# A change to a kernel

A Trainium2 kernel in Tile. Each change is traced through the code before it is run; then its result is given, and at the end why.

## The inputs

From the reference program:

~~~python
D_MODEL = 1024
BATCH = 1
SEQ = 512
DEPTH = 1
DEC_BATCH = 1
DEC_SEQ = 64
PAST_LEN = 512
CHUNK = 64
HEAD_DIM = 64
A_HEADS = 8
B_HEADS = 8
IDX_HEADS = 4
IDX_DIM = 64
TOPK_MAX = 256
ROPE_THETA = 500000.0
ROT_DIM = HEAD_DIM // 4
Q_BLOCK = 128
N_GROUPS = 4
EXPERTS_PER_GROUP = 8
N_EXPERTS = N_GROUPS * EXPERTS_PER_GROUP
TOP_K_EXPERTS = 2
D_EXPERT = 256
N_BRANCHES = 2
RMS_EPS = 1e-6
A_WIDTH = A_HEADS * HEAD_DIM
B_WIDTH = B_HEADS * HEAD_DIM
IN_WIDTH = 3 * A_WIDTH + IDX_HEADS * IDX_DIM + IDX_DIM + IDX_HEADS + 3 * B_WIDTH + N_BRANCHES * D_MODEL
kernel_name = 'hybrid_dsa_stickbreak_hmoe_stream_step'
_drawn_inputs = setup_inputs
def setup_inputs(seed: int = 0) -> dict:
    key = jax.random.key(seed)
    ks = jax.random.split(key, 26)
    def nrm(k, shape, scale=1.0):
        return jax.random.normal(k, shape, jnp.float32) * scale
    return {
        'x_prompt': nrm(ks[0], (BATCH, SEQ, D_MODEL)),
        'x_sample': nrm(ks[1], (DEC_BATCH, DEC_SEQ, D_MODEL)),
        'cache_a_k': nrm(ks[2], (DEPTH, DEC_BATCH, PAST_LEN, A_HEADS, HEAD_DIM)),
        'cache_a_v': nrm(ks[3], (DEPTH, DEC_BATCH, PAST_LEN, A_HEADS, HEAD_DIM)),
        'cache_a_kidx': nrm(ks[4], (DEPTH, DEC_BATCH, PAST_LEN, IDX_DIM)),
        'cache_b_k': nrm(ks[5], (DEPTH, DEC_BATCH, PAST_LEN, B_HEADS, HEAD_DIM)),
        'cache_b_v': nrm(ks[6], (DEPTH, DEC_BATCH, PAST_LEN, B_HEADS, HEAD_DIM)),
        'c_prompt': nrm(ks[7], (BATCH, D_MODEL)),
        'c_sample': nrm(ks[8], (DEC_BATCH, D_MODEL)),
        'w_ada': nrm(ks[9], (DEPTH, D_MODEL, 6 * D_MODEL), 0.5 * D_MODEL ** -0.5),
        'b_ada': nrm(ks[10], (DEPTH, 6 * D_MODEL), 0.02),
        'norm1_g': 1.0 + nrm(ks[11], (DEPTH, D_MODEL), 0.02),
        'w_in': nrm(ks[12], (DEPTH, D_MODEL, IN_WIDTH), D_MODEL ** -0.5),
        'qnorm_g': 1.0 + nrm(ks[13], (DEPTH, HEAD_DIM), 0.02),
        'knorm_g': 1.0 + nrm(ks[14], (DEPTH, HEAD_DIM), 0.02),
        'w_up_a': nrm(ks[15], (DEPTH, A_WIDTH, D_MODEL), A_WIDTH ** -0.5),
        'w_up_b': nrm(ks[16], (DEPTH, B_WIDTH, D_MODEL), B_WIDTH ** -0.5),
        'w_out': nrm(ks[17], (DEPTH, D_MODEL, D_MODEL), D_MODEL ** -0.5),
        'norm2_g': 1.0 + nrm(ks[18], (DEPTH, D_MODEL), 0.02),
        'w_rg': nrm(ks[19], (DEPTH, D_MODEL, N_GROUPS), D_MODEL ** -0.5),
        'b_rg': nrm(ks[20], (DEPTH, N_GROUPS), 0.01),
        'w_re': nrm(ks[21], (DEPTH, D_MODEL, N_EXPERTS), D_MODEL ** -0.5),
        'b_re': nrm(ks[22], (DEPTH, N_EXPERTS), 0.01),
        'w_e_gate': nrm(ks[23], (DEPTH, N_EXPERTS, D_MODEL, D_EXPERT), D_MODEL ** -0.5),
        'w_e_up': nrm(ks[24], (DEPTH, N_EXPERTS, D_MODEL, D_EXPERT), D_MODEL ** -0.5),
        'w_e_down': nrm(ks[25], (DEPTH, N_EXPERTS, D_EXPERT, D_MODEL), D_EXPERT ** -0.5),
    }
def setup_inputs(seed=0):
    import zlib
    import numpy as np
    out = dict(_drawn_inputs(seed))
    spreads = {}
    factors = {'cache_a_k': 2.903,
     'cache_a_kidx': 2.841,
     'cache_b_k': 8.0,
     'cache_b_v': 3.18,
     'norm1_g': 2.896,
     'qnorm_g': 8.0,
     'knorm_g': 2.926,
     'norm2_g': 5.411,
     'b_rg': 8.0,
     'b_re': 8.0}
    for name, (base, spread) in spreads.items():
        noise = np.random.default_rng([zlib.crc32(name.encode()), seed]).standard_normal(out[name].shape)
        drawn = base * np.exp(spread * noise) if base else spread * noise
        out[name] = jnp.asarray(drawn.astype(out[name].dtype))
    for name, factor in factors.items():
        out[name] = (out[name] * factor).astype(out[name].dtype)
    return out
~~~

## The kernel

This version passes the check below. Parts that the changes do not touch are left out, as marked.

~~~python
from contextlib import ExitStack
import numpy as np
import concourse.bass as bass
import concourse.tile as tile
from concourse import mybir
from concourse._compat import with_exitstack
F32 = mybir.dt.float32
F32R = mybir.dt.float32r
BF = mybir.dt.bfloat16
I32 = mybir.dt.int32
AF = mybir.ActivationFunctionType
ALU = mybir.AluOpType
# ... lines 13 to 20 left out
NT = 5
EPS = 1e-6
KD = 8
# ... lines 24 to 40 left out
def body(ctx, tc, I, O):
# ... lines 42 to 49 left out
    ps = ctx.enter_context(tc.tile_pool(name="ps", bufs=1, space=PSUM))
# ... lines 51 to 53 left out
    mm_ps, s_ps, tp_ps, av_ps = bank("mm", 2), bank("s", 3), bank("tp", 2), bank("av", 1)
# ... lines 55 to 81 left out
    w8 = ctx.enter_context(tc.tile_pool(name="w8", bufs=1, side="right"))
    V_cm, Vp = open_pool(name="V", bufs=1, side="right")
    wada = I["w_ada"][0].rearrange("(k p) n -> p k n", p=128)
# ... lines 85 to 94 left out
    hT = hTp.tile([128, KD, 1216], F32R, name="hT")
# ... lines 96 to 99 left out
    def load_x(t):
        r = rows(t)
        xt[t] = xp.tile([128, D], F32, name="x", tag="x", bufs=4)
        sp.dma_start(xt[t][:r], I["x_prompt"][0, t * 128:t * 128 + r] if t < 4 else I["x_sample"][0])
# ... lines 104 to 126 left out
        w = wa0[hf, k] = xp.tile([128, 2, 512], F32, name="wa0", tag="raw", bufs=8)
        sp.dma_start(w, wada[:, k, 0:2048].rearrange("p (v n) -> p v n", v=2)[:, :, hf * 512:(hf + 1) * 512])
    ada = {}
    def ada_part(hf, k):
        if k == 0:
            ada[hf] = av_ps("ada0")
        w, p = wa0[hf, k], ada[hf]
        for j in range(4):
            pe.matmul(p[32 * j:32 * j + 32, 0:256], cl[:, k].rearrange("p g r -> p (g r)"),
                      w[:, j // 2, (j % 2) * 256:(j % 2) * 256 + 256], start=(k == 0), stop=(k == KD - 1))
    def ada_last(hf):
        p = ada[hf]
        m = xp.tile([128, 256], F32, name="m0", tag="m0", bufs=1)
        dve.tensor_copy(m, p[:, 0:256])
        tpm = tp_ps("tpm")
        for b in range(2):
            pe.transpose(tpm[:, b * 128:(b + 1) * 128], m[:, b * 128:(b + 1) * 128], ident)
        for g in range(2):
            dve.tensor_add(mod1[:, g, :, hf * 4:hf * 4 + 4].rearrange("p v (j b) -> p v j b", j=2),
                           tpm[:, 0:256].rearrange("p (b v j r) -> p v j b r", b=2, v=2, j=2)[:, :, :, :, 16 * g],
                           prT[:, 0:16].rearrange("p (v h j b) -> p v h j b", v=2, h=2, j=2)[:, :, hf])
            dve.scalar_tensor_tensor(s1[:, g, hf * 4:hf * 4 + 4], mod1[:, g, 1, hf * 4:hf * 4 + 4], 1.0,
                                     prT[:, 48 + hf * 4:52 + hf * 4], op0=ALU.add, op1=ALU.mult)
    rope = hTp.tile([128, NT, 32], F32, name="rope")
    trib = hTp.tile([128, 192], BF, name="trib")
    trib_f = xp.tile([128, 192], F32, name="trib_f", tag="modrow", bufs=1)
    gq = hTp.tile([128, 2, 64], F32, name="gq")
    def load_weights(src, n, pool_=None, tag="raw", bufs=2):
        raw = (pool_ or w8).tile([128, src.shape[0] // 128, n], F32, name="raw", tag=tag, bufs=bufs)
        sp.dma_start(raw, src.rearrange("(k p) n -> p k n", p=128))
        return raw
    def weight_tiles(n, pool_=None, tags=("whi", "wlo"), bufs=2, kk=KD):
        return [(pool_ or w8).tile([128, kk, n], F32R, name=nm, tag=tag, bufs=bufs)
                for nm, tag in zip(("whi", "wlo"), tags)]
    def split_loaded(raw, hi, lo, a, eng):
        act.copy(hi[:, a:a + 2], raw[:, a:a + 2])
        eng.tensor_tensor(lo[:, a:a + 2], raw[:, a:a + 2], hi[:, a:a + 2].bitcast(F32), op=ALU.subtract)
    def split_weights(src, n, eng=dve):
# ... lines 165 to 171 stand in the diff
            a, b = lhs_hi(k), lhs_lo(k)
            pe.matmul(p[:, :n], a, hi[:, k, :], start=(k == 0), stop=False)
            pe.matmul(p[:, :n], a, lo[:, k, :], start=False, stop=False)
            pe.matmul(p[:, :n], b, hi[:, k, :], start=False, stop=(k == KD - 1))
    hn = {}
    def norm_in(k, eng):
        h = hn[k] = hTp.tile([128, NTOK], F32, name="h", tag="sg", bufs=4)
        for g, a, b in ((0, 0, 512), (1, 512, 576)):
            eng.tensor_scalar(h[:, a:b], xnT[:, k, a:b], s1[:, g, k:k + 1], mod1[:, g, 0, k:k + 1],
                              op0=ALU.mult, op1=ALU.add)
    def norm_hi(k):
        for g, a, b in ((0, 0, 512), (1, 512, 576)):
            act.activation(hT[:, k, a:b], xnT[:, k, a:b], AF.Identity, scale=s1[:, g, k:k + 1],
                           bias=mod1[:, g, 0, k:k + 1])
    def norm_lo(k):
        dve.tensor_sub(hT[:, k, LP:LP + 576], hn[k], hT[:, k, 0:576].bitcast(F32))
        pool.tensor_copy(hT[:, k, LS:LS + 64], hT[:, k, LP + 512:LP + 576].bitcast(F32))
    first_rows = {}
    def index_part(t, hi, lo, ks):
        p = first_rows[t] if t in first_rows else (mm_ps if t in (4, 0) else s_ps)("pj")
        first_rows[t] = p
        if t < 4:
            three(p, 324, lambda k: hT[:, k, HP + t * 128:HP + t * 128 + 128],
                  lambda k: hT[:, k, LP + t * 128:LP + t * 128 + 128], hi, lo, ks)
        else:
            for k in range(*ks):
                pe.matmul(p[:, :324], hT[:, k, HS:HS + 128], hi[:, k, :], start=(k == 0), stop=False)
                pe.matmul(p[:, :324], hT[:, k, HS:HS + 128], lo[:, k, :], start=False, stop=(k == KD - 1))
    with tc.manual_schedule(engines=ENG):
        load_x(0)
        sp.dma_start(ident, I["c_ident"])
        load_x(1)
        sp.dma_start(csil[0:8], I["c_prompt"].rearrange("o (k p) -> (o k) p", p=128))
        sp.dma_start(csil[8:16], I["c_sample"].rearrange("o (k p) -> (o k) p", p=128))
        load_x(2)
        sp.dma_start(prow[0:48], I["b_ada"].rearrange("o (k p) -> (o k) p", p=128))
        sp.dma_start(prow[48:56], I["norm1_g"].rearrange("o (k p) -> (o k) p", p=128))
        sp.dma_start(prow[56:64], I["norm2_g"].rearrange("o (k p) -> (o k) p", p=128))
# ... lines 210 to 215 left out
        hi, lo = wqk = weight_tiles(324, Vp, ("v", "v", "v"), 3)
        raw = load_weights(I["w_in"][0][:, CQI:CQI + 324], 324, Vp, "v", 3)
# ... lines 218 to 248 left out
        sp.dma_start(rope[:, 0:4, :], I["c_rope"][0:512].rearrange("(t p) c -> p t c", p=128))
        sp.dma_start(rope[0:64, 4, :], I["c_rope"][512:576])
        sp.dma_start(gq[:, 0, :], I["qnorm_g"].to_broadcast([128, 64]))
        sp.dma_start(gq[:, 1, :], I["knorm_g"].to_broadcast([128, 64]))
        sp.dma_start(trib_f, I["c_causal"])
# ... lines 254 to 261 left out
        split_loaded(raw, hi, lo, 0, dve)
        norm_hi(2)
        norm_lo(2)
        split_loaded(raw, hi, lo, 2, dve)
        norm_hi(3)
        norm_lo(3)
        split_loaded(raw, hi, lo, 4, pool)
        split_loaded(raw, hi, lo, 6, pool)
        ada_part(1, 0)
        for k in range(4):
            for t in (0, 1, 2, 3, 4):
                index_part(t, hi, lo, (k, k + 1))
                if k == 3 and t == 1:
                    ada_last(1)
                    for kk in (4, 6):
                        norm_in(kk, dve)
                    for kk in (5, 7):
                        norm_in(kk, pool)
                    for kk in range(4, 8):
                        norm_hi(kk)
                        norm_lo(kk)
            for kk in ((1, 2), (3, 4), (5, 6, 7), ())[k]:
                ada_part(1, kk)
        for k in range(4, 7):
            for t in range(5):
                index_part(t, hi, lo, (k, k + 1))
        dve.tensor_scalar(trib, trib_f, -1.0e9, None, op0=ALU.mult)
    x_cm.__exit__(None, None, None)
    w_in = I["w_in"][0]
    fillers = []
    def stacked_sum(p, n):
        u = work.tile([64, 324], F32, name="vsum", tag="vsum")
        act.copy(u[:, :n], p[64:128, :n])
        dve.tensor_add(u[:, :n], p[0:64, :n], u[:, :n])
        return u[:, :n]
    def stacked(p, n, lhs, hi, lo):
        for k in range(KD):
            pe.matmul(p[:, :n], lhs(k), hi[:, k, :], start=(k == 0), stop=False)
            pe.matmul(p[:, :n], lhs(k), lo[:, k, :], start=False, stop=(k == KD - 1))
        return stacked_sum(p, n)
    def steps(g, n=999):
        for _ in range(n):
            if next(g, "end") == "end":
                return
    pending = []
    def advance():
        for g in list(pending):
            if next(g, True):
                pending.remove(g)
    def flush():
        while pending:
            advance()
# ... lines 314 to 320 stand in the diff
        for t in (4, 0, 1, 2, 3):
            p = banks[t % 2]("pj")
            for k in range(KD):
                if t < 4:
                    three(p, 256, lambda k: hT[:, k, HP + t * 128:HP + t * 128 + 128],
                          lambda k: hT[:, k, LP + t * 128:LP + t * 128 + 128], hi, lo, (k, k + 1))
                else:
                    pe.matmul(p[:, :256], hT[:, k, HS:HS + 128], hi[:, k, :], start=(k == 0), stop=False)
                    pe.matmul(p[:, :256], hT[:, k, HS:HS + 128], lo[:, k, :], start=False, stop=(k == KD - 1))
                if k < KD - 1:
                    yield
            pending.append(handler(t, p[:, :256] if t < 4 else stacked_sum(p, 256)))
            advance()
            yield
    def project(c0, n, handler, order=(4, 0, 1, 2, 3), w=None, banks=(mm_ps, mm_ps)):
        hi, lo = w or split_weights(w_in[:, c0:c0 + n], n, pool)
        for _ in range(3):
            if fillers:
                fillers.pop(0)()
        for t in order:
            p = banks[t % 2]("pj")
            if t < 4:
                three(p, n, lambda k: hT[:, k, HP + t * 128:HP + t * 128 + 128],
                      lambda k: hT[:, k, LP + t * 128:LP + t * 128 + 128], hi, lo)
                pending.append(handler(t, p[:, :n]))
            else:
                pending.append(handler(t, stacked(p, n, lambda k: hT[:, k, HS:HS + 128], hi, lo)))
            advance()
    def three_T(p, hi, lo, cs, a, b, ks=(0, KD)):
        for k in range(*ks):
            pe.matmul(p[:, :b - a], hi[:, k, cs], hT[:, k, a:b], start=(k == 0), stop=False)
            pe.matmul(p[:, :b - a], lo[:, k, cs], hT[:, k, a:b], start=False, stop=False)
            pe.matmul(p[:, :b - a], hi[:, k, cs], hT[:, k, LP + a:LP + b], start=False, stop=(k == KD - 1))
    def project_T(w, n, dst, dst_s):
        hi, lo = w
        for _ in range(4):
            if fillers:
                fillers.pop(0)()
        for cc in range(n // 128):
            for a, b in ((0, 256), (256, 576)):
                p = mm_ps("pj")
                three_T(p, hi, lo, slice(cc * 128, cc * 128 + 128), a, b)
# ... lines 363 to 366 left out
                advance()
    def do_rope(dst, src, t, nh, eng=dve):
# ... lines 369 to 372 left out
        eng.tensor_tensor(a[:r, :nh], src[:, :, 0:16], tab[:, :, 0:16].to_broadcast([r, nh, 16]), op=ALU.mult)
        turned_ = src[:, :, 0:16].rearrange("p h (i c) -> p h i c", i=2)[:, :, ::-1]
        eng.tensor_tensor(b[:r, :nh].rearrange("p h (i c) -> p h i c", i=2), turned_,
                          tab[:, :, 16:32].rearrange("p o (i c) -> p o i c", i=2).to_broadcast([r, nh, 2, 8]), op=ALU.mult)
        eng.tensor_tensor(dst[:, :, 0:16], a[:r, :nh], b[:r, :nh], op=ALU.add)
# ... lines 378 to 383 left out
        tp = tp_ps("tpq")
# ... lines 385 to 396 left out
    def normed_handler(c, gi, out, dst_p, dst_s, both=True):
        def f(t, p):
            r = rows(t)
            if t % 2 or not both:
                y = work.tile([128, 4, 64], F32, name="yn", tag="yh", bufs=3)
            else:
                y = Wp.tile([128, 4, 64], F32, name="yn", tag="wb", bufs=3)
            src = p[:r].rearrange("p (h d) -> p h d", h=4)
            sq = Tp.tile([128, 4, 64], F32, name="sqh", tag="sqh", bufs=2)
            act.activation(sq[:r], src, AF.Square)
            dve.tensor_mul(y[:r], src, gq[:r, gi, None, :].to_broadcast([r, 4, 64]))
            ss = small.tile([128, 4], F32, name="ssh", tag="ssh")
            dve.reduce_sum(ss[:r], sq[:r], axis=AX.X)
            rs = rstd_of(ss[:r], 4, 1.0 / 64, "rsh")
            yield
            dve.tensor_mul(y[:r], y[:r], rs[:, :, None].to_broadcast([r, 4, 64]))
            do_rope(y[:r], y[:r], t, 4, pool)
            yf = y.rearrange("p h d -> p (h d)")
            if out:
                sp.dma_start(out_rows(out, t, c * 256, 256), yf[:r])
            yield
            yield
            if t < 4:
                to_T(yf, t, c if gi else None, dst_p[:, 2 * c:2 * c + 2, ..., t * 128:t * 128 + 128])
            else:
                to_T(yf, t, c, dst_s[:, 2 * c:2 * c + 2])
        return f
# ... lines 424 to 447 left out
    def qk_tiles():
        return (Tp.tile([128, 4, 2, SEQ], F32R, name="qT", tag="qT"), Tp.tile([128, 4, DEC], F32, name="qS", tag="qS"),
                Tp.tile([128, 4, SEQ], F32, name="kT", tag="kT"), Tp.tile([128, 4, DEC], F32, name="kN", tag="kN"))
    def cache_load(src):
        raw = w8.tile([128, 4, 512], F32, name="craw", tag="raw", bufs=2)
        sp.dma_start(raw, src.rearrange("o b (c p) h d -> p (o b c) (h d)", p=128))
        return raw
    def cache_pair(raw, pr):
        tp = tp_ps("tpc")
        for c in range(4):
            pe.transpose(tp[:, c * 128:(c + 1) * 128], raw[:, c, pr * 128:(pr + 1) * 128], ident)
        kc = Tp.tile([128, 512], F32, name="kc", tag="kc", bufs=2)
        act.copy(kc, tp)
        return kc
    def key_rounded(hh, kT, c, j):
        a, b = 64 * j, 64 - 64 * j
        dve.tensor_copy(hh[a:a + 64], kT[a:a + 64, c])
        dve.tensor_copy(hh[b:b + 64], hh[a:a + 64].bitcast(F32))
    def key_rest(lo, hh, kT, c):
        for j in range(2):
            a = 64 * j
            dve.tensor_sub(lo[a:a + 64], kT[a:a + 64, c], hh[j][a:a + 64].bitcast(F32))
    def keys_in_sg(kT, c, hh):
        while len(hh) < 3:
            x = hTp.tile([128, SEQ], F32R, name="kx", tag="sg", bufs=4)
            if len(hh) < 2:
                key_rounded(x, kT, c, len(hh))
            else:
                key_rest(x, hh, kT, c)
            hh.append(x)
            yield
    def keys_in_raw(kT, c, hh):
        ex = w8.tile([128, 2048], F32R, name="kx", tag="raw", bufs=2)
        hh += [ex[:, 512 * i:512 * i + 512] for i in range(3)]
        for j in range(2):
            key_rounded(hh[j], kT, c, j)
            yield
        key_rest(hh[2], hh, kT, c)
# ... lines 486 to 490 left out
        acc[t] = hTp.tile([128, NTOK], F32, name=f"acc{t}", tag="sg", bufs=4)[:, :nk]
# ... lines 492 to 496 left out
    for j in range(2):
        sp.dma_start(kir[:, :, j, :], I["cache_a_kidx"].rearrange("o b (c p) d -> p (o b c) d", p=128))
# ... lines 499 to 524 left out
        tp = tp_ps("tpi")
        pe.transpose(tp[:, 0:r], kk[:r].rearrange("p h d -> p (h d)"), ident[:r, :r])
        key_halves(kiT[:, :, t * 128:t * 128 + 128] if t < 4 else kiS[:, :, 512:576], tp[:, 0:r])
        tp = tp_ps("tpq")
# ... lines 529 to 531 left out
    def scores(t):
        r = rows(t)
        nk = (t + 1) * 128 if t < 4 else 576
        for h in range(4):
            rel = Xp.tile([128, 576], F32, name="rel", tag="rel", bufs=2)
            parts = ((0, 512), (512, 576)) if t == 4 else ((0, nk),)
            for a, b in parts:
                s = s_ps("sidx")
# ... lines 540 to 562 left out
    for t in (4, 0, 1, 2, 3):
        p = first_rows[t][:, :324]
        index_part(t, *wqk, (7, KD))
        pending.append(qk_handler(t, p if t < 4 else stacked_sum(p, 324)))
        advance()
# ... lines 568 to 571 left out
    with tc.high_priority(offset=-1000000):
# ... lines 573 to 575 left out
    def ada_filler(i, k):
        def f():
            if k == 0:
                ada_p[i] = s_ps("adas")
# ... lines 580 to 583 left out
    def ada_finish(i, p):
        m = ada_rows(p, Wp)
        br = Wp.tile([128, 512], F32, name="brow", tag="brow", bufs=1)
        for j in range(4):
            sp.dma_start(br[32 * j:32 * j + 32, :],
                         I["b_ada"][:, 2048 * (i + 1) + 512 * j:2048 * (i + 1) + 512 * (j + 1)].to_broadcast([32, 512]))
        dve.tensor_add(m, m, br)
        if i == 1:
            g2row = Wp.tile([64, 512], F32, name="g2row", tag="brow", bufs=1)
            for j in range(2):
                sp.dma_start(g2row[32 * j:32 * j + 32, :],
                             I["norm2_g"][:, 512 * j:512 * (j + 1)].to_broadcast([32, 512]))
# ... lines 596 to 599 left out
    def transposed(E, nk, copy):
        tp = tp_ps("tpe")
# ... lines 602 to 604 left out
        PT = Wp.tile([128, 640], F32, name="PT", tag="PT", bufs=3)
        copy(PT[:, :nk], tp[:, :nk])
        return PT
    def transposed_s(E):
        PT = Wp.tile([128, 640], F32, name="PT", tag="PT", bufs=3)
        tp = tp_ps("tpe")
        for c in range(4):
            pe.transpose(tp[:, c * 128:(c + 1) * 128], E[:, c * 128:(c + 1) * 128], ident)
        act.copy(PT[:, :512], tp)
        tp = tp_ps("tpe")
        pe.transpose(tp[:64, :128], E[:, 512:576], ident)
        act.copy(PT[:64, 512:640], tp[:64, :128])
        return PT
    def mix(items, fill, total, lags, after={}):
        weight = sum(it[1] for it in items)
        done, due, n = 0, 0.0, len(items)
        def more(w):
            nonlocal done, due
            due += w * total / weight / 2
            k = int(due) - done
            if k > 0:
                steps(fill, k)
                done += k
        for i in range(n + lags[-1]):
            w = items[i][1] if i < n else 0
            for st, lag in reversed(list(enumerate(lags[:-2]))[1:]):
                if 0 <= i - lag < n:
                    items[i - lag][0][1](st)
            if 0 <= i - lags[-2] < n:
                items[i - lags[-2]][0][2]()
            if i < n:
                items[i][0][0]()
            more(w)
            if 0 <= i - lags[-1] < n:
                items[i - lags[-1]][0][3]()
            more(w)
            if i in after:
                after[i]()
        steps(fill)
    def out_bank(t):
        return av_ps("o")
    def mix_prompt(c, qT, hh, v, oT, probs, then):
        st = {}
        def head(t, j):
            nk = (t + 1) * 128
            def scores():
                if t == 3 and j == 0:
                    steps(hh["next"])
                k = hh[c]
                s = s_ps("sa")
                qs = slice(t * 128, (t + 1) * 128)
                pe.matmul(s[:, :nk], qT[:, c, j, qs], k[j][:, :nk], start=True, stop=False)
                pe.matmul(s[:, :nk], qT[64 * j:64 * j + 64, c, j, qs], k[2][64 * j:64 * j + 64, :nk],
                          start=False, stop=not probs["mask"])
                if probs["mask"]:
                    pe.matmul(s[:, nk - 128:nk], identb, trib[:, 0:128], start=False, stop=True)
                st["e", t, j] = probs["f"](t, nk, [s], 0)
                next(st["e", t, j])
# ... lines 663 to 669 stand in the diff
                st["pt", t, j] = transposed(st["x", t, j], nk, probs["copy"][j])
            def values():
                if j == 0:
                    return
                if t == 3:
                    st["o"] = out_bank(t)
                o = st["o"]
                for kc in range(t + 1):
                    for i in range(2):
                        pe.matmul(o[64 * i:64 * i + 64, t * 128:(t + 1) * 128],
                                  v[:, kc, (2 * c + i) * 64:(2 * c + i + 1) * 64],
                                  st["pt", t, i][:, kc * 128:(kc + 1) * 128], start=(kc == 0), stop=(kc == t))
                if t == 0:
# ... lines 683 to 689 stand in the diff
            for c in range(4):
                for j in range(2):
                    pe.matmul(s2[64 * j:64 * j + 64, c * 64:(c + 1) * 64], qS[64 * j:64 * j + 64, c],
                              kN[64 * j:64 * j + 64, c], start=True, stop=not probs["mask"])
                if probs["mask"]:
                    pe.matmul(s2[:, c * 64:(c + 1) * 64], identb, trib[:, 128:192], start=False, stop=True)
            st["pre"] = probs["pre"](s2)
# ... lines 697 to 704 stand in the diff
                    pe.matmul(s[64 * j:64 * j + 64, :], qS[64 * j:64 * j + 64, c],
                              st["k", c][64 * j:64 * j + 64], start=True, stop=True)
# ... lines 707 to 713 stand in the diff
                st["pt", c] = transposed_s(st["x", c])
# ... lines 715 to 721 stand in the diff
                        h = 2 * c + j
                        lhs = (vc[:, kc] if kc < 4 else v[0:64, 4])[:, h * 64:(h + 1) * 64]
                        pe.matmul(o[64 * j:64 * j + 64, c * 64:(c + 1) * 64], lhs,
                                  PT[:w, kc * 128 + 64 * j:kc * 128 + 64 * j + 64], start=(kc == 0), stop=(kc == 4))
                if c == 3:
                    dve.tensor_copy(oT[:, :, 512:576], o[:, 0:256].rearrange("p (c q) -> p c q", c=4))
            return (scores, middle, turn, values), 12 if probs["mask"] else 5
        return [pair(c) for c in range(4)]
    def softmax_pre(s2):
        x2 = Wp.tile([128, 2, 256], F32, name="x2", tag="pre", bufs=1)
        dve.tensor_copy(x2[:, 0], s2[:, 0:256])
        return x2
    turns = [0]
    def softmax_probs(t, nk, s, c):
        turns[0] += 1
        X = Wp.tile([128, 577], F32, name="X", tag="wa" if turns[0] % 2 else "wb", bufs=3)
        mn = small.tile([128, 2], F32, name="mn", tag="mn")
        n0 = min(nk, 512)
        dve.tensor_tensor_reduce(X[:, :n0], s[0][:, :n0], sel[t][:, :n0], op0=ALU.add, op1=ALU.min,
                                 scale=-0.125, scalar=3.0e38, accum_out=mn[:, 0:1])
        m = mn[:, 0:1]
        if t == 4:
            dve.tensor_tensor_reduce(X[:, 512:576], s[1][:, 0, c * 64:(c + 1) * 64], sel[t][:, 512:576], op0=ALU.add,
                                     op1=ALU.min, scale=-0.125, scalar=mn[:, 0:1], accum_out=mn[:, 1:2])
            m = mn[:, 1:2]
        yield
        sm = small.tile([128, 2], F32, name="sm", tag="sm")
        act.activation(X[:, :nk], X[:, :nk], AF.Exp, bias=m, scale=-1.0, accum_out=sm[:, 0:1])
        yield
        dve.reciprocal(sm[:, 1:2], sm[:, 0:1])
        pool.tensor_tensor(X[:, :nk], X[:, :nk], sm[:, 1:2].to_broadcast([128, nk]), op=ALU.mult)
        yield X
    def stick_pre(s2):
        kb = Wp.tile([128, 2, 256], F32, name="kbp", tag="pre", bufs=1)
        act.activation(kb[:, 0], s2[:, 0:256], AF.Sigmoid, scale=-0.125)
        act.activation(kb[:, 1], s2[:, 0:256], AF.Sigmoid, scale=0.125)
        return kb
    def stick_probs(t, nk, s, c):
        K = Wp.tile([128, 577], F32, name="K", tag="wa", bufs=3)
        B = Wp.tile([128, 576], F32, name="B", tag="wb", bufs=3)
# ... lines 762 to 773 left out
    pa = {"mask": False, "f": softmax_probs, "pre": softmax_pre, "copy": (act.copy, dve.tensor_copy)}
    pb = {"mask": True, "f": stick_probs, "pre": stick_pre, "copy": (act.copy, dve.tensor_copy)}
    def o_tile(name):
        return v_tile(name)[:, 0:4 * NTOK].rearrange("p (c q) -> p c q", c=4)
    qbT, qbS, kbT, kbN = qk_tiles()
    vb = v_tile("vb").rearrange("p (t c) -> p t c", t=NT)
    for c in range(2):
        project(CKB + 256 * c, 256, plain_handler(c, "bk", kbT, kbN))
    for c in range(2):
        project(CVB + 256 * c, 256, v_handler(c, "bv", vb))
    def load_in(c0):
        return load_weights(w_in[:, c0:c0 + 256], 256)
    def split_in(raw):
        w = weight_tiles(256)
        steps(conv_g(raw, w, pool))
        return w
    def v_load(src):
        vc = w8.tile([128, 4, 512], F32, name="vc", tag="raw", bufs=2)
        sp.dma_start(vc, src.rearrange("o b (c p) h d -> p (o b c) (h d)", p=128))
        return vc
    wq = [split_in(load_in(CQB + 256 * c)) for c in range(2)]
    while fillers:
        fillers.pop(0)()
    raws = [load_in(CVA + 256 * c) for c in range(2)]
    project_T(wq[0], 256, qbT[:, 0:2], qbS[:, 0:2])
    wva = [split_in(raws[0])]
    rawB = cache_load(I["cache_b_k"])
    project_T(wq[1], 256, qbT[:, 2:4], qbS[:, 2:4])
    wva.append(split_in(raws[1]))
    vcB = v_load(I["cache_b_v"])
    flush()
    va = v_tile("va").rearrange("p (t c) -> p t c", t=NT)
    obT = o_tile("obT")
    def next_keys(make, kT):
        def f(c, hh):
            hh[c] = []
            return make(kT, c, hh[c]) if c < 4 else iter(())
        return f
    def gates(pc, nm, ghi, glo, sg):
        for cc in range(2):
            if pc and (nm, cc) == ("b", 1):
                sgt = Gp.tile([128, NTOK], F32, name="sg", tag="sg", bufs=1)
            else:
                sgt = hTp.tile([128, NTOK], F32, name="sg", tag="sg", bufs=4)
            sg[nm, cc] = sgt
            for a, b in ((0, 256), (256, 576)):
                p = mm_ps("pg")
                for k in range(KD):
                    three_T(p, ghi, glo, slice(cc * 128, cc * 128 + 128), a, b, (k, k + 1))
                    if k < KD - 1:
                        yield
                act.activation(sgt[:, a:b], p[:, :b - a], AF.Sigmoid)
                yield
    with tc.manual_schedule(engines=ENG):
        later = {}
        def fill_b():
            yield from project_g(wva[0], v_handler(0, "av", va))
            w = later["ka0"] = weight_tiles(256)
            cv, pj = conv_g(later["raw_ka0"], w), project_g(wva[1], v_handler(1, "av", va))
            for i, _ in enumerate(pj):
                if i % 6 == 5:
                    steps(cv, 1)
                yield
        def load_ka():
            later["raw_ka0"] = load_in(CKA)
        def load_ka1():
            later["raw_ka1"] = load_in(CKA + 256)
        then = next_keys(keys_in_sg, kbT)
# ... lines 842 to 848 stand in the diff
        flush()
        qaT, qaS, kaT, kaN = qk_tiles()
        def weave_conv(pj, raw):
            w = weight_tiles(256)
            cv = conv_g(raw, w)
            for i, _ in enumerate(pj):
                if i % 8 == 7:
                    steps(cv, 1)
            return w
        raw_q0 = load_in(CQA)
        wka1 = weave_conv(project_g(later["ka0"], normed_handler(0, 1, "ak", kaT, kaN), (mm_ps, s_ps)), later["raw_ka1"])
        raw_q1 = load_in(CQA + 256)
        wqa0 = weave_conv(project_g(wka1, normed_handler(1, 1, "ak", kaT, kaN), (mm_ps, s_ps)), raw_q0)
# ... lines 862 to 892 stand in the diff
    ohl = {}
    for nm, src in (("b", obT), ("a", oaT)):
        hl = Gp.tile([128, 2, 4, NTOK], F32R, name="o" + nm + "hl")
        act.copy(hl[:, 0], src)
        dve.tensor_sub(hl[:, 1], src, hl[:, 0].bitcast(F32))
        ohl[nm] = hl
    V_cm.__exit__(None, None, None)
    T8p = ctx.enter_context(tc.tile_pool(name="T8", bufs=4, side="right"))
    G1_cm, G1p = open_pool(name="G1", bufs=1, side="right")
    def bcast(pool_, v, g, tag):
        b = pool_.tile([128, D], F32, name=f"bc{v}{g}", tag=tag)
        sp.dma_start(b, mod_d[g, v:v + 1, :].to_broadcast([128, D]))
        return b
    g1 = [bcast(G1p, 0, 0, "g1p"), bcast(G1p, 0, 1, "g1s")]
    def t8(t, shape, name):
        return T8p.tile(shape, F32R, name=name, tag="t8" if t < 4 else "t4", bufs=4 if t < 4 else 1)
    order = (4, 0, 1, 2, 3)
    pos = {t: i for i, t in enumerate(order)}
    mT = [t8(t, [128, KD, 256 if t < 4 else 128], f"mT{t}") for t in range(NT)]
    zrow = Gp.tile([128, D], F32, name="zrow")
    pool.memset(zrow, 0.0)
    zero_rows = [O["y"][NTOK + 128 * i:NTOK + 128 * i + 128] for i in range(2)]
    for pc in range(4):
        sg = first if pc == 0 else {}
        for nm, g0 in (("a", 0), ("b", 1024)):
            if pc:
                steps(gates(pc, nm, *split_weights(w_in[:, CG + g0 + pc * 256:CG + g0 + pc * 256 + 256], 256), sg))
            for _ in range(2 if pc == 0 else 1):
                if zero_rows:
                    sp.dma_start(zero_rows.pop(), zrow)
        for nm, up in (("a", I["w_up_a"][0]), ("b", I["w_up_b"][0])):
            uhi, ulo = split_weights(up[:, pc * 256:pc * 256 + 256], 256)
            o = ohl[nm]
            for cc in range(2):
                cs = slice(cc * 128, (cc + 1) * 128)
                for a, b in ((0, 256), (256, 576)) if pc < 3 else ((256, 576), (0, 256)):
                    p = mm_ps("pu")
                    n = b - a
# ... lines 931 to 945 left out
    w_out = I["w_out"][0]
# ... lines 947 to 949 left out
        raw = w8.tile([128, KD, 256], F32, name="raw", tag="raw", bufs=2)
        sp.dma_start(raw, w_out[:, pc * 256:(pc + 1) * 256].rearrange("(k p) n -> p k n", p=128))
        raw_out.append(raw)
    def split_out():
        raw = raw_out.pop(0)
        hi = w8.tile([128, KD, 256], F32R, name="whi", tag="whi", bufs=2)
        lo = w8.tile([128, KD, 256], F32R, name="wlo", tag="wlo", bufs=2)
        wo.append((hi, lo))
        for a in range(0, KD, 2):
            act.copy(hi[:, a:a + 2], raw[:, a:a + 2])
        for a in range(0, KD, 2):
            dve.tensor_tensor(lo[:, a:a + 2], raw[:, a:a + 2], hi[:, a:a + 2].bitcast(F32), op=ALU.subtract)
# ... lines 962 to 967 left out
    for t in order:
        y[t] = E1.tile([128, D], F32, name="y", tag="wy", bufs=5)
        sp.dma_start(y[t][:rows(t)], I["x_prompt"][0, t * 128:(t + 1) * 128] if t < 4 else I["x_sample"][0])
    Z_cm, Zp = open_pool(name="Zp", bufs=1)
    wr = Yp.tile([128, KD, 36], F32, name="wr")
    sp.dma_start(wr[:, :, 0:4], I["w_rg"][0].rearrange("(k p) n -> p k n", p=128))
    sp.dma_start(wr[:, :, 4:36], I["w_re"][0].rearrange("(k p) n -> p k n", p=128))
    brt = Yp.tile([128, 36], F32, name="brt")
    sp.dma_start(brt[:, 0:4], I["b_rg"].to_broadcast([128, 4]))
    sp.dma_start(brt[:, 4:36], I["b_re"].to_broadcast([128, 32]))
    tri = Yp.tile([128, 128], BF, name="tri")
    trif = work.tile([128, 128], F32, name="trif", tag="yh", bufs=3)
    sp.dma_start(trif, I["c_tri"])
# ... lines 981 to 1015 left out
    def router_shift():
        pc_ = s_ps("cst")
# ... lines 1018 to 1023 left out
        for g in range(2):
            pb_ = s_ps("cstb")
# ... lines 1026 to 1028 left out
    def out_part(t, pc, w, ks=(0, KD), p=None):
        hi, lo = w
        p = mm_ps("po") if p is None else p
        if t < 4:
            three(p, 256, lambda k: mT[t][:, k, 0:128], lambda k: mT[t][:, k, 128:256], hi, lo, ks)
            if ks[1] < KD:
                return p
        u = p[:, 0:256] if t < 4 else stacked(p, 256, lambda k: mT[t][:, k, :], hi, lo)
# ... lines 1037 to 1057 left out
        tp = (bank_ or tp_ps)("tph")
# ... lines 1059 to 1077 left out
    def gain(t, a2, parts):
# ... lines 1079 to 1081 left out
        for eng, a, b in parts:
            eng.tensor_tensor(h_[t][:r, a:b], y[t][:r, a:b], a2[:r, a:b], op=ALU.mult)
# ... lines 1084 to 1088 left out
    def shift_turns(t, sh2):
# ... lines 1090 to 1096 left out
        for eng, a in ((dve, 0), (pool, 64)):
            hv = [h2[t][:, i].rearrange("q (k p) -> q p k", k=KD)[:, a:a + 64] for i in range(2)]
            act.copy(hv[0], hp[:, a:a + 64])
            if eng is dve:
                low = hv
            else:
                eng.tensor_tensor(hv[1], hp[:, a:a + 64], hv[0].bitcast(F32), op=ALU.subtract)
        yield
        dve.tensor_tensor(low[1], hp[:, 0:64], low[0].bitcast(F32), op=ALU.subtract)
    def halves(t, cut):
# ... lines 1107 to 1110 left out
        for eng, a, b in ((dve, 0, cut), (pool, cut, D)):
# ... lines 1112 to 1114 left out
            parts.append((eng, ps_, hv))
            yield
        for eng, ps_, hv in parts:
            if t < 4:
                eng.tensor_tensor(hv[1], hp[:, ps_], hv[0].bitcast(F32), op=ALU.subtract)
            else:
                eng.tensor_tensor(hv[0][64:128], hp[:64, ps_], hv[0][:64].bitcast(F32), op=ALU.subtract)
# ... lines 1122 to 1169 left out
    def ranks(p):
        rk = rks[p] = s_ps("rk")
# ... lines 1172 to 1229 left out
    def slot_table():
        hot, rhs = table
        tb = s_ps("tb")
# ... lines 1233 to 1241 left out
    wg_ = I["w_e_gate"][0].rearrange("e (p k) f -> e p k f", k=KD)
    wu_ = I["w_e_up"][0].rearrange("e (p k) f -> e p k f", k=KD)
    wd_ = I["w_e_down"][0].rearrange("e (p k) d -> e p k d", k=2)
# ... lines 1245 to 1247 left out
    def ring_tile(k, n, name):
        parts, tag = ring[turnstile[0] % len(ring)]
        turnstile[0] += 1
        if parts == 2:
            return [E1.tile([128, k // 2, n], F32, name=name, tag=tag, bufs=5 if tag == "wy" else 4) for _ in range(2)]
        w = (w8 if parts else E2).tile([128, k, n], F32, name=name, tag=tag, bufs=2 if parts else 1)
        return [w[:, a * k // 2:(a + 1) * k // 2] for a in range(2)]
    def expert_tiles(e, tags=None):
        out, todo = [], []
        for i, (nm, src, k, n) in enumerate((("g", wg_, KD, FE), ("u", wu_, KD, FE), ("d", wd_, 2, D))):
# ... lines 1258 to 1268 left out
    def load(todo):
        for _, _, w, src in todo:
# ... lines 1271 to 1275 left out
    def weave(*gens):
        gens = list(gens)
        while gens:
            for g in list(gens):
                if next(g, "end") == "end":
# ... lines 1281 to 1299 left out
    def gathered_T(base, n, oh=None):
        xTs = [Ep.tile([128, KD, 128], F32, name="xT", tag="xT", bufs=3) for _ in range((n + 127) // 128)]
# ... lines 1302 to 1304 left out
        for kp in range(4):
            p = mm_ps("pxg")
# ... lines 1307 to 1313 left out
            for i, xT in enumerate(xTs):
# ... lines 1315 to 1322 left out
    def expert_parts(xT, c0, w, wp, ws, out, gw=None):
        gu = s_ps("gu")
# ... lines 1325 to 1343 left out
        dn = s_ps("dn")
# ... lines 1345 to 1357 left out
    def put_rows(ye, idx_ap, e=None):
        st = pool.indirect_dma_start(out=y_rows, out_offset=bass.IndirectOffsetOnAxis(ap=idx_ap, axis=0),
# ... lines 1360 to 1362 left out
        for p, o in enumerate(puts):
            if (e - p) % 4:
                tc.declare_no_dep(st.ins, o.ins, reason="experts of different groups never share a row")
        puts.append(st)
# ... lines 1367 to 1369 left out
    with tc.manual_schedule(engines=ENG):
# ... lines 1371 to 1374 left out
        for i, t in enumerate(order):
# ... lines 1376 to 1393 left out
        chain, slot, both = iter(()), iter(()), ((dve, 0, 640), (pool, 640, D))
        for i, t in enumerate(order[1:4]):
# ... lines 1396 to 1468 left out
        turn(3, 6, 8, s_ps)
        first = [tp_ps("pxg"), tp_ps("pxg"), mm_ps("pxg"), mm_ps("pxg")]
        columns_part(first, 0, 1, hots["oh"], (0, 4))
        logits(3, 6, 8)
        columns_part(first, 0, 1, hots["oh"], (4, KD))
# ... lines 1474 to 1477 left out
        chain4, slot, weights = choose(4), slots(3), choice_weights()
        rk, rk4 = ranks(3), ranks(4)
        steps(rk, 1)
        columns_part(first, 1, 2, hots["oh"])
        for _ in range(9):
# ... lines 1483 to 1486 left out
        columns_part(first, 2, 3, hots["oh"])
# ... lines 1488 to 1490 left out
        columns_part(first, 3, 4, hots["oh"])
# ... lines 1492 to 1499 left out
        columns_part(first, 4, 5, hots["oh"])
        xTs = [Ep.tile([128, KD, 128], F32, name="xT", tag="xT", bufs=3) for _ in range(2)]
        for i in range(2):
            for kp in range(4):
                evac(kp, xTs[i][:, 2 * kp:2 * kp + 2],
                     first[kp].rearrange("p (k c) -> p k c", k=2)[:, :, 128 * i:128 * i + 128])
# ... lines 1506 to 1517 left out
    def overflow_blocks():
        pc_ = s_ps("cnt")
# ... lines 1520 to 1566 left out
    with tc.For_i(0, nov, 1) as it:
# ... lines 1568 to 1574 left out
        tb = s_ps("tbo")
# ... lines 1576 to 1589 left out
_INS = ['x_prompt', 'x_sample', 'cache_a_k', 'cache_a_v', 'cache_a_kidx', 'cache_b_k', 'cache_b_v', 'c_prompt',
# ... lines 1591 to 1612 left out
def kernel(**inputs):
    import concourse.bacc as bacc
    from concourse.bass_utils import run_bass_kernel_spmd
    nc = bacc.Bacc("TRN2", target_bir_lowering=False, num_devices=1)
    arrays, I, O = {}, {}, {}
    feeds = {n: np.ascontiguousarray(inputs[n]) for n in _INS}
    feeds.update(_constants())
    for n, a in feeds.items():
        arrays["in_" + n] = a
        I[n] = nc.dram_tensor("in_" + n, a.shape, mybir.dt.from_np(a.dtype), kind="ExternalInput").ap()
# ... lines 1623 to 1625 left out
    with tile.TileContext(nc) as tc:
        body(tc, I, O)
    r = run_bass_kernel_spmd(nc, [arrays], core_ids=[0])
    y = r.results[0]["out_y"]
    return (y[None, :SEQ], y[None, SEQ:NTOK]) + tuple(r.results[0]["out_" + n] for n, _ in _OUTS[1:])
~~~

## The check

Each version is built for the chip and then run in the instruction-level simulator with its race detector on. The run must end, and the outputs must be finite and agree with the reference within bounds. A version can fail by a data race, a semaphore race, a deadlock, NaN or inf, wrong values, a read of memory that it has not written, or a refusal by the build. The simulator fills memory that was never written with NaN and refuses most reads of bytes that still belong to an earlier tile. Tile gives a tile its slot at its first write; tiles of one tag take their slots in the order in which the code first writes them, while other ready work may be reordered; a deadlock over slots is found when the kernel is built.

## Change 1, to the kernel above

~~~diff
--- before.py
+++ after.py
@@ -165,7 +165,7 @@
         raw = load_weights(src, n)
         hi, lo = weight_tiles(n, kk=src.shape[0] // 128)
         for a in range(0, raw.shape[1], 2):
-            split_loaded(raw, hi, lo, a, eng)
+            split_loaded(raw, hi, lo, a, eng if a > 2 else dve)
         return hi, lo
     def three(p, n, lhs_hi, lhs_lo, hi, lo, ks=(0, KD)):
         for k in range(*ks):
@@ -314,7 +314,7 @@
     def conv_g(raw, w, eng=dve):
         hi, lo = w
         for a in range(0, KD, 2):
-            split_loaded(raw, hi, lo, a, eng)
+            split_loaded(raw, hi, lo, a, eng if a > 2 else dve)
             yield
     def project_g(w, handler, banks=(mm_ps, mm_ps)):
         hi, lo = w
@@ -663,7 +663,7 @@
                 if t == 0:
                     if j == 0:
                         hh["next"] = then(c + 1, hh)
-                    steps(hh["next"], 2 - j if probs["mask"] else 9)
+                    steps(hh["next"], 2 - j if c < 1 or probs["mask"] else 9)
             def middle(_):
                 st["x", t, j] = next(st["e", t, j])
             def turn():
@@ -683,7 +683,7 @@
                     dve.tensor_copy(oT[:, c, 0:512], o)
             return (scores, middle, turn, values), (4, 5, 6, 7)[3 - t]
         return [head(t, j) for t in range(3, -1, -1) for j in range(2)]
-    def mix_sample(qS, kN, raw, vc, v, oT, probs):
+    def mix_sample(qS, kN, cached, v, oT, probs):
         st = {}
         def first():
             s2 = s_ps("s2")
@@ -697,8 +697,8 @@
         def pair(c):
             def scores():
                 if c == 0:
-                    st["k", 0] = cache_pair(raw, 0)
-                    st["k", 1] = cache_pair(raw, 1)
+                    st["k", 0] = cache_pair(cached[0], 0)
+                    st["k", 1] = cache_pair(cached[0], 1)
                     first()
                 s = s_ps("ss")
                 for j in range(2):
@@ -707,7 +707,7 @@
                 st["e", c] = probs["f"](4, 576, [s, st["pre"]], c)
                 next(st["e", c])
                 if 0 < c < 3:
-                    st["k", c + 1] = cache_pair(raw, c + 1)
+                    st["k", c + 1] = cache_pair(cached[0], c + 1)
             def middle(_):
                 st["x", c] = next(st["e", c])
             def turn():
@@ -715,7 +715,7 @@
             def values():
                 if c == 0:
                     st["o"] = out_bank(4)
-                o, PT = st["o"], st["pt", c]
+                o, PT, vc = st["o"], st["pt", c], cached[1]
                 for kc in range(5):
                     w = 128 if kc < 4 else 64
                     for j in range(2):
@@ -842,7 +842,7 @@
         hh = {}
         hh["next"] = then(0, hh)
         steps(hh["next"], 3)
-        items = mix_sample(qbS, kbN, rawB, vcB, vb, obT, pb)
+        items = mix_sample(qbS, kbN, (rawB, vcB), vb, obT, pb)
         for c in range(4):
             items += mix_prompt(c, qbT, hh, vb, obT, pb, then)
         mix(items, fill_b(), 80, (0, 1, 3, 4), after={4: load_ka, 8: load_ka1})
@@ -862,31 +862,44 @@
         raw_ga = load_in(CG)
         wqa1 = weave_conv(project_g(wqa0, normed_handler(0, 0, None, qaT, qaS), (mm_ps, s_ps)), raw_q1)
         raw_gb = load_in(CG + 1024)
-        wga = weave_conv(project_g(wqa1, normed_handler(1, 0, None, qaT, qaS), (mm_ps, s_ps)), raw_ga)
-        rawA = cache_load(I["cache_a_k"])
         oaT = o_tile("oaT")
         first = {}
         def fill_a():
             w = weight_tiles(256)
-            cv = conv_g(raw_gb, w)
-            for i, _ in enumerate(gates(0, "a", *wga, first)):
+            cv = conv_g(raw_ga, w)
+            for i, _ in enumerate(project_g(wqa1, normed_handler(1, 0, None, qaT, qaS, False), (mm_ps, mm_ps))):
+                if i % 8 == 7:
+                    steps(cv, 1)
+                yield
+            wb = weight_tiles(256)
+            cv = conv_g(raw_gb, wb)
+            for i, _ in enumerate(gates(0, "a", *w, first)):
+                if i % 3 == 2:
+                    advance()
                 if i % 3 == 0:
                     steps(cv, 1)
                 yield
-            yield from gates(0, "b", *w, first)
+            yield from gates(0, "b", *wb, first)
         fill = fill_a()
         while pending:
             steps(fill, 6)
             advance()
-        vcA = later["vc"] = v_load(I["cache_a_v"])
-        then = next_keys(keys_in_raw, kaT)
+        in_sg, in_raw = next_keys(keys_in_sg, kaT), next_keys(keys_in_raw, kaT)
+        def then(c, hh):
+            return (in_sg if c < 2 else in_raw)(c, hh)
         hh = {}
-        def keys_0():
-            hh["next"] = then(0, hh)
-        items = mix_sample(qaS, kaN, rawA, vcA, va, oaT, pa)
+        hh["next"] = then(0, hh)
+        steps(hh["next"], 3)
+        items = []
         for c in range(4):
             items += mix_prompt(c, qaT, hh, va, oaT, pa, then)
-        mix(items, fill, 36, (0, 1, 2, 4, 5), after={3: keys_0})
+        cached = [None, None]
+        def load_k():
+            cached[0] = cache_load(I["cache_a_k"])
+        def load_v():
+            cached[1] = v_load(I["cache_a_v"])
+        items += mix_sample(qaS, kaN, cached, va, oaT, pa)
+        mix(items, fill, 76, (0, 1, 2, 4, 5), after={23: load_k, 31: load_v})
     W_cm.__exit__(None, None, None)
     T_cm.__exit__(None, None, None)
     G_cm, Gp = open_pool(name="Gp", bufs=1)
~~~

### Trace

1. The hunks, in order.
- `split_weights` and `conv_g`: for a = 0 and 2 the subtract into `lo` runs on `dve`. Tags raw, whi, wlo.
- `mix_prompt.scores`: key generator step count becomes `2 - j if c < 1 or probs["mask"] else 9`. Tags sg and raw.
- `mix_sample`, four hunks: `raw` and `vc` become `cached[0]` and `cached[1]`, looked up when the closure runs.
- Branch B call passes `(rawB, vcB)`.
- Branch A: the `wqa1` projection moves into `fill_a` on mm banks with `both=False`. Keys 0 and 1 go to tag sg, keys 2 and 3 to tag raw. Prompt items come first, the sample items last. The caches load after items 23 and 31. The fill total becomes 76.

2. Engine change. `dve.tensor_tensor` into F32R `lo` is what `split_loaded(raw, hi, lo, 0, dve)` and the default `eng=dve` already issue: two SBUF inputs, both starting at partition 0. Only callers passing `pool` change. Branch B has `mask` True, so its step count stays `2 - j`, and the tuple holds the same tiles.

3. Fill lengths. `project_g` yields 8 per tile, 5 tiles: 40. `gates` yields 7 + 1 per block, 2 blocks, 2 `cc`: 32. The total is 40 + 32 + 32 = 104. Is 76 too few? Before `mix`: after `wqa0`, handler t=3 has had 1 advance and t=2 has had 2, of the 4 each needs. The `while pending` loop runs `steps(fill, 6)` then `advance()`:
- Trips 1, 2 (fill 12): the projection appends t4 at step 8, with its own advance. Old t=2 and old t=3 finish.
- Trip 3 (18): t0 appended at 16, t4 finishes, t0 has 2.
- Trip 4 (24): t1 appended at 24, t0 finishes, t1 has 2.
- Trip 5 (30): t1 has 3.
- Trip 6 (36): t2 appended at 32, t1 finishes, t2 has 2.
- Trip 7 (42): t3 appended at 40, t2 finishes, t3 has 2. Gates i=0, 1 carry no advance.
- Trip 8 (48): gates i=2 and i=5 advance, t3 finishes, `pending` is empty.

So 48 steps are spent before `mix`, 56 remain, and the closing `steps(fill)` drains any rest. All of `qaT`, `qaS`, `kaT`, `kaN` are written in program order before the first score reads them. `cv` for `raw_ga` steps at i = 7, 15, 23, 31, giving all four parts before gates a reads `w`.

4. Pace in `mix`. Weights: `(4, 5, 6, 7)[3 - t]` gives 44 per c, 176 in all. The sample adds 4 × 5 = 20, total 196, so 76/196 = 0.388 steps per unit. Fill positions: gates a is 41–72, and its second `sgt` is first written at 64. Gates b is 73–104, with `sgt` first writes at 80 and 96. Cumulative weights: item 5 ends at 30 (fill 59), item 7 at 44 (65), item 13 at 74 (76), item 14 at 81 (79), item 15 at 88 (82), item 23 at 132 (99), item 27 at 150 (104).

5. Tag sg, `bufs=4`. First writes in order: ga0 at fill 48, then k0a, k0b, k0c from `steps(hh["next"], 3)`. All four slots are now held. The ga and gb tiles live until the output phase, because `first` keeps them. Whether `acc` tiles of this tag still hold slots through `sel` lies in lines left out and is not decided here.

6. Next allocations. At item 6 (t=0, j=0, c=0) `then(1, hh)` selects `in_sg`, and 2 steps write k1a and k1b. Item 7 writes k1c. Fill 64 writes ga1 during item 7's `more`. Which slot can k1a take? The last readers of k0a are item 6's score matmul `k[j]` and `key_rest` from step 5. Both come earlier in program order, so k1a gets k0a's slot once PE passes them.

7. k1b at item 6. Held at that point: ga0, k1a, k0b, k0c. k0b is last read by item 7's `pe.matmul(s[:, :nk], qT[:, c, j, qs], k[j]...)` with j=1, and k0c by `k[2][64 * j:...]` in item 7. ga0 is not freed until much later. So the DVE copy into k1b, issued in item 6, waits on PE work of item 7.

8. Does that PE work depend on DVE work queued behind k1b? The block is under `tc.manual_schedule(engines=ENG)`. The Trainium skill, "PSUM — Partial Sum Buffer", states that the VectorE queue is strict FIFO and that matmuls start in program order. The `more(w)` in iteration 6 issues fill 60–62: gate matmuls of ga1 on an mm bank, reading `w` and `hT`. Their bank was freed by an ACT sigmoid, not by DVE. Also ahead of item 7's scores on PE: `values` of item 1, needing PT of items 0 and 1, made earlier, and `turn` of item 3 at iteration 7. That turn needs X of item 3 after `dve.reciprocal`, issued at iteration 5 (lag 2), before k1b. Its tp bank, one of two, was last used by item 1's turn, copied by `dve.tensor_copy` at iteration 5. The s bank for item 7, one of three, is item 4's, read by DVE at iteration 4. None of these sits behind k1b, so this wait resolves.

9. The count that does not resolve. After item 7's scores, k0b and k0c free: k1b takes one, and k1c takes the other. Held: ga0, k1a, k1b, k1c, which is four of four. At fill 64, in item 7's second `more` (44 × 0.388 = 17.06, fill 65), `act.activation(sgt[:, a:b], p...)` writes ga1 and needs a fifth slot. The `pc and (nm, cc) == ("b", 1)` escape is false for pc=0. The first free slot is k1a, last read by item 14's scores on PE.

10. Can PE reach item 14 with ACT blocked at that sigmoid? ScalarE is in-order as well. The `AF.Exp` of item 7 is issued at iteration 8, behind the sigmoid. Item 7's `turn` at iteration 11 transposes X on PE and needs that Exp. It precedes item 14's scores in the PE stream. The cycle is: sigmoid ga1 → slot of k1a → PE scores 14 → PE turn of item 7 → Exp of item 7 → sigmoid ga1. Gate matmuls at fill 73 onward also need the mm bank that this sigmoid has not drained.

11. The rest, briefly. Tag raw, 2 slots: `raw_gb` is consumed by fill 50. Key tile c=2 is written at item 14 and key tile c=3 at item 22. `load_k` after item 23 takes c=2's slot, last read at item 23. `load_v` after item 31 takes c=3's slot, last read at item 31. `cached[0]` is first read at item 32 and `cached[1]` at iteration 37, so both are set in time.

12. Weighing. The data order, the engine changes and the raw tag close. Tag sg asks for five live tiles at fill 64 with four slots, and the release lies behind the blocked ACT instruction in an ordered stream. The margin is about one fill step. A later ga1 write, at item 8, would still fall before item 14, so the cycle stands. The build should report a slot deadlock.

Verdict before the run: it deadlocks (chance of passing: 17 in 100).

### Result

The version deadlocked.

~~~text
DeadlockException: Deadlock detected!
Tile sg_4244 (needed by I-4337, InstActivation from kernel.py::825) is waiting for a slot of tag 'sg' (without tag= or offset=, a tile's tag is its name) of pool 'hT' (bufs=4); all of that tag's slots are held by kx_4288, kx_4291, kx_4328, sg_4103.
Tile tpe_4391 (needed by I-4392, InstMatmult from kernel.py::604) is waiting for a slot of tag 'tp' of pool 'ps' (bufs=2); all of that tag's slots are held by tpe_4346, tpe_4370.
If the tiles on a line above must be live at the same time, raise bufs= for their tag or give some of them another tag.
  line 1639, in kernel: with tile.TileContext(nc) as tc:
~~~

## Why change 1 failed

Another version passed the same check. Against the failing version:

~~~diff
--- before.py
+++ after.py
@@ -881,8 +881,8 @@
                 yield
             yield from gates(0, "b", *wb, first)
         fill = fill_a()
-        while pending:
-            steps(fill, 6)
+        for _ in range(3):
+            steps(fill, 5)
             advance()
         in_sg, in_raw = next_keys(keys_in_sg, kaT), next_keys(keys_in_raw, kaT)
         def then(c, hh):
~~~

Tag `sg` has `bufs=4`, and five tiles must be live at once; code and message give this rule. `while pending` spends 48 fill steps, so the first gate tile (likely `sg_4103`) is written before `mix`, and `first` keeps it. Items 6 and 7 write the three `keys_in_sg` tiles for c=1, likely `kx_4288`, `kx_4291`, `kx_4328`. At fill step 64, in iteration 7, the sigmoid `I-4337` needs a fifth slot for `sg_4244`. The earliest release is item 14's scores.

The Trainium skill, "PSUM — Partial Sum Buffer", says ScalarE and VectorE queues are strictly in order and matmuls start in program order. Likely, item 4's `act.copy` out of `tpe_4346` stands behind the sigmoid, and item 5's `dve.tensor_copy` out of `tpe_4370` stands behind item 7's `dve.reciprocal`, which needs the blocked `AF.Exp`. So item 6's transpose gets no `tp` slot, and PE never reaches item 14.

The original kernel kept branch A's keys in tag `raw`, away from the gate tiles.

The repair, `for _ in range(3): steps(fill, 5)`, spends 15 steps. At 76/196 steps per weight unit, the gate writes at fill 48, 64 and 80 fall in iterations 15, 23 and 30, after the last score that reads `sg` keys, and 96 in the final drain. This is a cure: no fifth tile is ever live.

On a chip. The build stops while the instructions are being ordered, so no program exists and nothing reaches a chip.

The trace in hindsight. Step 9 decided it, on the counts of steps 3 and 4, which recount correctly: one gate tile and three `kx` hold `sg`, as the message lists.

Step 12's "margin is about one fill step" is false. The write is step 16 of `mix`; item 13 ends at step 28, so it must come at least 13 steps later to follow item 14's scores.

Step 10's cycle through item 7's turn holds, but PE likely stops an iteration earlier, at item 6's turn, for a `tp` slot.

Step 5's doubt about `acc`, on left-out lines, is settled: none is among the holders. Step 8 assumed that `manual_schedule` keeps code order. No second fault was named.

To carry over. When a change moves tiles into a tag that long-lived tiles already use, or shifts the pace of interleaved generators, count the live tiles at each first write against `bufs`. Where the count exceeds it, check whether the releasing read depends on work queued behind the waiting instruction.
